# A change to a kernel

A Trainium2 kernel in raw Bass. Each change is traced through the code before it is run; then its result is given, and at the end why.

## The inputs

From the reference program:

~~~python
D_MODEL = 1024
BATCH = 1
SEQ = 2048
DEPTH = 2
DEC_BATCH = 1
DEC_SEQ = 64
PAST_LEN = 2048
CHUNK = 64
HEAD_DIM = 64
QBLK = 128
BRANCH_W = D_MODEL // 2
H_A = BRANCH_W // HEAD_DIM
A_BACK_CHUNKS = 8
A_WINDOW = A_BACK_CHUNKS * CHUNK
A_REL_CLIP = 128
H_B = BRANCH_W // HEAD_DIM
FORGET_BIAS_INIT = 4.0
H_C = BRANCH_W // HEAD_DIM
KV_C = max(1, H_C // 4)
C_WINDOW = 128
C_BACK_CHUNKS = C_WINDOW // CHUNK
H_D = BRANCH_W // HEAD_DIM
H_IDX = 4
D_IDX = 64
TOPK_MAX = 256
NUM_BUCKETS = 32
T5_MAX_DISTANCE = 128
NORM_EPS = 1e-6
NEG_INF = -1e30
N_AB = DEPTH - DEPTH // 2
N_CD = DEPTH // 2
D_A = H_A * HEAD_DIM
D_B = H_B * HEAD_DIM
D_C = H_C * HEAD_DIM
D_D = H_D * HEAD_DIM
D_MIX = D_A + D_B
AB_SIZES = (D_A, D_A, D_A, D_A, D_B, D_B, D_B, D_B, H_B)
CD_SIZES = (D_C, KV_C * HEAD_DIM, KV_C * HEAD_DIM, D_C, D_D, HEAD_DIM, HEAD_DIM, H_IDX * D_IDX, D_IDX, H_IDX, D_D)
P_AB = sum(AB_SIZES)
P_CD = sum(CD_SIZES)
kernel_name = 'hybrid_chunk_stream_encoder_step'
~~~

The reference program's inputs, by name, type and shape:

~~~text
x_prompt: float32 [1, 2048, 1024]
x_sample: float32 [1, 64, 1024]
cache_a_k: float32 [1, 1, 512, 8, 64]
cache_a_v: float32 [1, 1, 512, 8, 64]
cache_b_k: float32 [1, 1, 2048, 8, 64]
cache_b_v: float32 [1, 1, 2048, 8, 64]
cache_b_logf: float32 [1, 1, 2048, 8]
cache_c_k: float32 [1, 1, 128, 2, 64]
cache_c_v: float32 [1, 1, 128, 2, 64]
cache_d_k: float32 [1, 1, 2048, 64]
cache_d_v: float32 [1, 1, 2048, 64]
cache_d_idx: float32 [1, 1, 2048, 64]
norm_g: float32 [2, 1024]
w_in_ab: float32 [1, 1024, 4104]
b_forget: float32 [1, 8]
a_rel_table: float32 [1, 257, 8]
w_out_ab: float32 [1, 1024, 1024]
w_in_cd: float32 [1, 1024, 2756]
sinks_c: float32 [1, 8]
w_out_cd: float32 [1, 1024, 1024]
t5_table: float32 [32, 16]
final_g: float32 [1024]
~~~

## The kernel

This version passes the check below. Parts that the changes do not touch are left out, as marked.

~~~python
import numpy as np
import concourse.bass as bass
from concourse import mybir
from contextlib import ExitStack
F32 = mybir.dt.float32
BF16 = mybir.dt.bfloat16
F32R = mybir.dt.float32r
I32 = mybir.dt.int32
ALU = mybir.AluOpType
ACT = mybir.ActivationFunctionType
AX = mybir.AxisListType
P = 128
D = 1024
KT = D // P
SEQ = 2048
NB = SEQ // P + 1
LAST = NB - 1
OWN = 64
ROWS = NB * P
HD = 64
PAIR = 2 * HD
HALF = D // 2
BANK = 512
CHUNK_TILES = BANK // P
TOPK = 256
NIDX = 4
RC = -(-ROWS // BANK)
TW = 448
TUNITS = HALF // P * RC
VW_W = 2 * HD + HD + NIDX
KC_U, KD_U, QI_U = 0, RC, 2 * RC
QG2_UNITS = 2 * TUNITS + 2 * NB
NEG = -1e30
LOWEST = -3.0e38
EPS = 1e-6
FIRST_SEL = 2
N_SIGN = 6
SEL_BLOCKS = [*range(FIRST_SEL + 1, NB - N_SIGN + 1), FIRST_SEL, *range(NB - N_SIGN + 1, NB)]
# ... lines 39 to 49 left out
def rows_of(ap):
    return ap.rearrange("(b p) c -> p b c", p=P)
class Ctx:
    pass
def allocate(nc, stack, prefix):
    sems = []
    def give_back():
        nc.clear_and_free_semaphores(sems)
# ... lines 58 to 63 left out
    def sem(name):
        sems.append(nc.alloc_semaphore(f"{prefix}_{name}"))
        return sems[-1]
    return sb, ps, sem
class BiasTiles:
    def __init__(self, nc, d, sb, ps, sem):
# ... lines 70 to 83 left out
        self.loaded, self.lines, self.rel, self.stored, self.flipped, self.kept, self.out = (sem(n) for n in (
# ... lines 85 to 89 left out
    def load(self, sp):
        d = self.d
        sp.dma_start(self.rev[:], d.a_rev).then_inc(self.loaded, 16)
        sp.dma_start(self.t5[:], d.t5_t).then_inc(self.loaded, 16)
        sp.dma_start(self.mask[:], d.mask_a).then_inc(self.loaded, 16)
        sp.dma_start(self.flip[:], d.flip).then_inc(self.loaded, 16)
    def move(self, sp):
        d, (LA, LT) = self.d, self.lengths
        sp.wait_ge(self.lines, 2 + len(d.t5_runs))
        sp.dma_start(d.line_a, self.line_a).then_inc(self.stored, 16)
        sp.dma_start(d.line_t, self.line_t[:]).then_inc(self.stored, 16)
        sp.wait_ge(self.rel, 1)
        sp.dma_start(d.line_d, self.line_d).then_inc(self.stored, 16)
        sp.wait_ge(self.stored, 48)
# ... lines 104 to 112 left out
    def reverse(self, pe, n):
        k, h, c0, c1 = self.pieces[n]
        if n == 0:
            pe.wait_ge(self.loaded, 64)
# ... lines 117 to 122 left out
    def draw(self, dve):
        nc, H, line_t, t5 = self.nc, self.H, self.line_t, self.t5
        dve.wait_ge(self.loaded, 64)
# ... lines 126 to 132 left out
    def keep(self, dve, n):
        k, h, c0, c1 = self.pieces[n]
        dve.wait_ge(self.flipped, n + 1)
        dst, src = self.tile[k][:, h, c0:c1], self.bank[n % 4][:, 0:c1 - c0]
        by_tile = lambda ap: ap.rearrange("p (t c) -> p t c", c=P)
        if k == 0:
            self.nc.vector.tensor_tensor(dst, src, self.mask[:, c0:c1], ALU.add).then_inc(self.kept, 1)
# ... lines 140 to 142 left out
        else:
            self.nc.vector.tensor_copy(dst, src).then_inc(self.kept, 1)
def first_norm(nc, d, h_hi, h_lo, wf, bf):
    with ExitStack() as st:
        sb, ps, sem = allocate(nc, st, "norm1")
# ... lines 148 to 163 left out
        G = KT // CHUNK_TILES
# ... lines 165 to 168 left out
        with nc.Block() as block:
# ... lines 170 to 208 left out
            def _(pool):
# ... lines 210 to 212 left out
                def leave(b):
                    pool.wait_ge(rounded, b + 1)
                    rows = slice(b * P, (b + 1) * P)
# ... lines 216 to 230 left out
            def _(pe):
                pe.wait_ge(consts, 32)
                for b in range(NB):
                    pe.wait_ge(scaled, b + 1)
                    for q in range(G):
# ... lines 236 to 238 left out
                        for k in range(CHUNK_TILES):
                            f = (q * CHUNK_TILES + k) * P
# ... lines 241 to 245 left out
            def _(dve):
# ... lines 247 to 253 left out
                for b in range(NB):
# ... lines 255 to 258 left out
                    for q in range(G):
                        u = b * G + q
                        dve.wait_ge(turned, u + 1)
                        ks = slice(q * CHUNK_TILES, (q + 1) * CHUNK_TILES)
                        nc.vector.tensor_tensor(h[b % 2][:, ks, :],
                                                pT[u % 4][:].rearrange("p (k n) -> p k n", k=CHUNK_TILES),
                                                g[:, ks].unsqueeze(2).broadcast_to([P, CHUNK_TILES, P]),
                                                ALU.mult).then_inc(kept, 1)
                    for n in pieces_behind(b):
                        tiles.keep(dve, n)
def group_units(kind):
# ... lines 270 to 275 stand in the diff
    NU = len(units)
    ring = Ring(NU, len(pA))
    turns = len(groups) // 2
    def load(sp):
        with sp.Fori(0, passes) as i:
# ... lines 281 to 287 stand in the diff
        with pe.Fori(0, passes) as i:
# ... lines 289 to 296 stand in the diff
                        w = min(BANK, ROWS - r * BANK)
                        last = nc.tensor.matmul(pA[s][:, 0:w], W[j % 2][:, k, c * P:(c + 1) * P],
                                                hT[:, k, r * BANK:r * BANK + w], start=(k == 0), stop=(k == KT - 1))
                    else:
                        last = nc.tensor.matmul(pA[s][:, 0:w], hT[:, k, r * P:(r + 1) * P],
                                                W[j % 2][:, k, 0:w], start=(k == 0), stop=(k == KT - 1))
                last.then_inc(mm, 1)
                if u == NU - 1 or units[u + 1][0] != j:
                    pe.wait_ge(mm, i * NU + u + 1)
                    pe.sem_inc(w_free[j % 2], 1)
    def evacuate(eng, mine, scalar):
        for s in mine:
            eng.sem_inc(ev[s], 1)
        if scalar:
            for s in range(2):
                eng.sem_inc(stored[s], 16)
        with eng.Fori(0, passes) as i:
            for u, (j, n, c, r) in enumerate(units):
                w = BANK if groups[j][0] == "T" else groups[j][1]
                s = ring.slot(u)
                if s in mine:
                    eng.wait_ge(mm, i * NU + u + 1)
                    eng.wait_ge(stored[s], ring.before(i, u) * 16 + 16)
                    if scalar:
                        nc.scalar.activation(stage[s][:, 0:w], pA[s][:, 0:w], ACT.Copy).then_inc(ev[s], 1)
                    else:
                        nc.vector.tensor_copy(stage[s][:, 0:w], pA[s][:, 0:w]).then_inc(ev[s], 1)
                if scalar:
                    eng.wait_ge(ev[s], ring.through(i, u) + 1)
                    eng.dma_start(dests[j](i, n), stage[s][:, 0:w]).then_inc(stored[s], 16)
        if scalar:
            for s in range(2):
                eng.wait_ge(stored[s], passes * ring.per_pass[s] * 16 + 16)
    return load, multiply, evacuate
def project_semaphores(sem, banks=2):
    return ([sem(f"w_in{j}") for j in range(2)], [sem(f"w_free{j}") for j in range(2)],
            sem("products"), [sem(f"staged{s}") for s in range(banks)], [sem(f"stored{s}") for s in range(2)],
            sem("passed_sp"))
def project_ab(nc, d, h_hi, h_lo, wf, bf):
    GW = BANK // 2
    PASSES, GROUPS = 2, 4 * HALF // GW
    with ExitStack() as st:
        sb, ps, sem = allocate(nc, st, "ab")
        raw = sb("W_raw", [P, KT, GW])
        W_hi = [sb(f"W_hi{j}", [P, KT, GW], F32R) for j in range(2)]
        W_lo = [sb(f"W_lo{j}", [P, KT, GW], F32R) for j in range(2)]
# ... lines 343 to 352 left out
        raw_in, rounded, split, mm, passed_sp, passed_dve = (sem(n) for n in (
            "raw_in", "w_rounded", "w_split", "products", "passed_sp", "passed_dve"))
        nf_split, nf_out = sem("nf_split"), sem("nf_out")
        w_free = [sem(f"w_free{j}") for j in range(2)]
        ev = [sem(f"staged{s}") for s in range(2)]
        stored = [sem(f"stored{s}") for s in range(2)]
        chunks = [(c, min(BANK, ROWS - c)) for c in range(0, ROWS, BANK)]
        units = []
        for j in range(GROUPS):
            mine = [(c, r) for c in range(GW // P) for r in range(RC)] if j < GROUPS // 2 else [(0, b) for b in range(NB)]
# ... lines 363 to 365 left out
        turns = GROUPS // 2
        PREFETCH = 2
        def dest(i, j, n):
            kind, half = j // 2, j % 2
            if kind < 2:
                return (d.q1, d.k1)[kind][bass.ds(i, 1), half * (GW // P * RC) + n].rearrange("g p c -> (g p) c")
            return (d.gate1, d.v1)[kind - 2][bass.ds(i, 1), n * P:(n + 1) * P, half * GW:(half + 1) * GW
# ... lines 373 to 380 left out
        def round_group(act, i, j):
            act.wait_ge(raw_in, i * (GROUPS * 16) + j * 16 + 16)
            act.wait_ge(w_free[j % 2], i * turns + j // 2 + 1)
# ... lines 384 to 388 left out
        def evacuate(eng, mine, scalar, prepare):
            for s in mine:
                eng.sem_inc(ev[s], 1)
            if scalar:
                for s in range(2):
                    eng.sem_inc(stored[s], 16)
            prepare(eng, 0, 0)
            with eng.Fori(0, PASSES) as i:
                for u, (j, n, c, r) in enumerate(units):
                    w = TW if j < GROUPS // 2 else GW
                    s = ring.slot(u)
                    if s in mine:
                        eng.wait_ge(mm, i * NU + u + 1)
                        eng.wait_ge(stored[s], ring.before(i, u) * 16 + 16)
                        if scalar:
                            nc.scalar.activation(stage[s][:, 0:w], pA[s][:, 0:w], ACT.Copy).then_inc(ev[s], 1)
                        else:
                            nc.vector.tensor_copy(stage[s][:, 0:w], pA[s][:, 0:w]).then_inc(ev[s], 1)
                    if scalar:
                        eng.wait_ge(ev[s], ring.through(i, u) + 1)
                        eng.dma_start(dest(i, j, n), stage[s][:, 0:w]).then_inc(stored[s], 16)
                    if n == PREFETCH:
                        prepare(eng, i + (j + 1) // GROUPS, (j + 1) % GROUPS)
            if scalar:
                for s in range(2):
                    eng.wait_ge(stored[s], PASSES * ring.per_pass[s] * 16 + 16)
        with nc.Block() as block:
            @block.sync
            def _(sp):
                def load(at, i, j):
                    if not isinstance(at, int) or at > 0:
                        sp.wait_ge(split, at)
                        sp.sem_inc(passed_sp, 1)
                    src = d.w_ab[bass.ds(i * GROUPS + j, 1)].rearrange("g (k p) c -> p (g k) c", p=P)
                    sp.dma_start(raw[:], src).then_inc(raw_in, 16)
# ... lines 424 to 453 left out
            def _(pe):
                for k in range(2):
                    pe.sem_inc(w_free[k], 1)
# ... lines 457 to 465 left out
                with pe.Fori(0, PASSES) as i:
                    for u, (j, n, c, r) in enumerate(units):
# ... lines 468 to 470 left out
                        pe.wait_ge(ev[s], ring.before(i, u) + 1)
                        if j < GROUPS // 2:
                            w = min(TW, ROWS - r * TW)
                            cols, rows = slice(c * P, (c + 1) * P), slice(r * TW, r * TW + w)
# ... lines 475 to 480 left out
                        last.then_inc(mm, 1)
                        if u == NU - 1 or units[u + 1][0] != j:
                            pe.wait_ge(mm, i * NU + u + 1)
                            pe.sem_inc(w_free[j % 2], 1)
# ... lines 485 to 520 left out
HEADS = 8
GROUP = BANK // P
# ... lines 523 to 613 left out
def attention_by_keys(nc, d, caches, q_src, k_src, v_src, ck_src, cv_src, out_dst):
# ... lines 615 to 621 left out
    with ExitStack() as st:
        sb, ps, sem = allocate(nc, st, "attAB")
# ... lines 624 to 626 left out
        NST = 3
# ... lines 628 to 670 left out
        def item_loads(sp, h, n):
# ... lines 672 to 676 left out
            elif h:
                sp.wait_ge(q_split, h)
            src = (k_src, q_src, ck_src)[n](h)
            for half in (slice(0, HD), slice(HD, P)):
# ... lines 681 to 684 left out
                sp.dma_start(dst, src).then_inc(raw_in[m % 2], 16)
        def forget_loads(sp, h):
# ... lines 687 to 689 left out
            for dst, src in ((k_b[j][FORGET:AUX, 0:SEQ], d.nf[0, :, g, 0:SEQ]),
                             (k_b[j][FORGET:AUX, SEQ:ROWS], d.nf[1, :, g, SEQ:ROWS]),
                             (c_b[j][FORGET:AUX, :], d.nf[1, :, g, 0:SEQ])):
                sp.dma_start(dst.bitcast(F32), src).then_inc(forget_in[j], 16)
# ... lines 694 to 717 left out
        def split_queries(dve, h):
# ... lines 719 to 723 left out
            nc.vector.scalar_tensor_tensor(q_a[j][HD:P, :], raw[m % 2][HD:P, 0:ROWS], HD ** -0.5,
                                           q_a[j][HD:P, :].bitcast(F32), ALU.mult, ALU.subtract).then_inc(q_split, 1)
# ... lines 726 to 742 left out
        with nc.Block() as block:
            @block.sync
            def _(sp):
                sp.dma_start(ident[:], d.ident).then_inc(ident_in, 16)
                for h in range(NH):
                    if kinds[h] == "A":
                        bias_loads(sp, h)
                    for n in range(ITEMS):
                        item_loads(sp, h, n)
                        if h == 0 and n == 1:
                            for dst, src in ((identb, d.identb), (tri, d.tri), (tri_t, d.tri_t)):
                                sp.dma_start(dst[:], src).then_inc(consts, 16)
# ... lines 755 to 787 left out
            def _(pe):
# ... lines 789 to 794 left out
                def maximum(m):
# ... lines 796 to 798 left out
                    if m == 0 or plan.units[plan.maxima[m - 1][0]][0] != h:
                        pe.wait_ge(k_split, 2 * h + 1)
                        pe.wait_ge(q_split, h + 1)
# ... lines 802 to 844 left out
                def scores(c):
# ... lines 846 to 852 left out
                    for x, (t, i0, n, at) in enumerate(pieces):
                        hi, lo, ks = operands(h, blocks[0], t)
                        w = plan.wide[u]
                        cols = slice((blocks[0] + i0) * P, (blocks[0] + i0) * P + n * w)
# ... lines 857 to 919 left out
            def _(act):
                def exponent(c):
# ... lines 922 to 925 left out
                    src = p_t[c % 2] if kind_of(c) == "B" else s_t[c % NST]
                    nc.scalar.activation(pt[c % NPT][:, 0:w], src[:, 0:w], ACT.Exp).then_inc(exped, 1)
# ... lines 928 to 954 left out
            def _(dve):
                def reduce(m):
# ... lines 957 to 959 left out
                    out, src = mx[u % 2][:, i, nth:nth + 1], p_s[g % 3][:, 0:n * P]
                    h, blocks = plan.units[u]
                    if kinds[h] == "B":
                        nc.vector.tensor_reduce(out, src, AX.X, ALU.max).then_inc(s_free, 1)
# ... lines 964 to 1069 left out
class BlockPlan:
    def __init__(self, kind, n_cache):
# ... lines 1072 to 1113 left out
        turns = lambda b: range(-(-self.tiles[b] // CHUNK_TILES)) if kind == "D" else range(0)
# ... lines 1115 to 1159 left out
def attention_by_blocks(nc, d, kind, q_first, key_srcs, out_dst):
# ... lines 1161 to 1167 left out
    NRAW, NPT, NST, NMASK, NES = 4, 4, 3, 3, 8
    with ExitStack() as st:
        sb, ps, sem = allocate(nc, st, "att" + kind)
# ... lines 1171 to 1181 left out
        q_raw = [sb(f"q_raw{k}", [P, HEADS, P]) for k in range(NRAW)]
# ... lines 1183 to 1219 left out
        q_in = [sem(f"q_in{k}") for k in range(NRAW)]
# ... lines 1221 to 1227 left out
        def key_loads(sp, m):
            g, n = items[m]
            own, cached = key_srcs(g)[0:2]
            for half in (slice(0, HD), slice(HD, P)):
                if n == 1:
                    sp.dma_start(raw[m][half, :], cached).then_inc(raw_in[m], 16)
                else:
                    sp.dma_start(raw[m][half, :].rearrange("p (r c) -> p r c", c=BANK), own).then_inc(raw_in[m], 16)
        def query_loads(eng, b):
            c = plan.block[b]
            if b >= NRAW:
                eng.wait_ge(q_split, b - NRAW + 1)
                eng.wait_ge(q_copied, b - NRAW + 1)
            for half in (slice(0, HD), slice(HD, P)):
                for odd in range(2):
                    src = d.qg2[q_first:q_first + TUNITS].rearrange("(c r) p n -> r p c n", r=RC)[
                        c // CHUNK_TILES, odd * HD:(odd + 1) * HD, :, c % CHUNK_TILES * P:(c % CHUNK_TILES + 1) * P]
                    dst = q_raw[b % NRAW][half].rearrange("p (c o) n -> p c o n", o=2)[:, :, odd, :]
                    eng.dma_start(dst, src).then_inc(q_in[b % NRAW], 16)
        def mask_loads(sp, b):
# ... lines 1248 to 1253 left out
            src = d.adm2[:, (1 - c) * P:2 * P] if c < FIRST_SEL else d.select[c, :, 0:w]
            sp.dma_start(msk[b % NMASK][:, 0:w], src).then_inc(mask_in[b % NMASK], 16)
# ... lines 1256 to 1272 left out
        with nc.Block() as block:
# ... lines 1274 to 1304 left out
            def _(pool):
                own = {}
                def prepare(b):
# ... lines 1308 to 1313 left out
                    nc.gpsimd.tensor_tensor(q_a[s][HD:P], q_raw[b % NRAW][HD:P], q_a[s][HD:P].bitcast(F32), ALU.subtract
                                            ).then_inc(q_split, 1)
                    pool.wait_ge(q_split, b + 1)
# ... lines 1317 to 1367 left out
            def _(pe):
# ... lines 1369 to 1392 left out
                def fill(f):
# ... lines 1394 to 1396 left out
                    if f == plan.fills_of[u][0]:
                        pe.wait_ge(q_split, b + 1)
# ... lines 1399 to 1503 left out
            def _(act):
# ... lines 1505 to 1509 left out
                def round_queries(b):
                    act.wait_ge(q_in[b % NRAW], 64 * (b // NRAW + 1))
                    if b >= NQ:
                        act.wait_ge(t_done, chunks_of_block(b - NQ)[-1] + 1)
                    nc.scalar.activation(q_a[b % NQ][:], q_raw[b % NRAW][:], ACT.Copy).then_inc(q_rounded, 1)
                    nc.scalar.activation(q_b[b % NQ][:], q_raw[b % NRAW][0:AUX], ACT.Copy, scale=only_q[:, 0:1]).then_inc(q_copied, 1)
# ... lines 1516 to 1534 left out
                def exponent(c):
# ... lines 1536 to 1541 left out
                    src = s_t[plan.biased[c] % NST] if plan.by_dve[c] else p_t[c % 2]
                    w = GROUP * plan.wide[plan.units[plan.chunks[c][0]][0]]
                    nc.scalar.activation(pt[c % NPT][:, 0:w], src[:, 0:w], ACT.Exp).then_inc(exped, 1)
# ... lines 1545 to 1581 left out
            def _(dve):
# ... lines 1583 to 1594 left out
                def reduce(f):
# ... lines 1596 to 1599 left out
                    for m in parts:
                        _, i, nth, a, n, is_near, at = plan.parts[m]
                        h = x * GROUP + i
                        if is_near and kind == "D":
                            if m == plan.parts_of[u][-1] - GROUP + 1:
                                dve.wait_ge(near_q, b + 1)
                            src = near[b % 2][:, h, (2 - n) * P:2 * P]
                        elif is_near:
                            src = bias[:, h, (2 - n) * P:2 * P]
                        else:
                            if m == plan.parts_of[u][0]:
                                dve.wait_ge(mask_in[b % NMASK], 16 * (b // NMASK + 1))
                            src = msk[b % NMASK][:, a * P:(a + n) * P]
# ... lines 1613 to 1617 left out
                def negate(u):
                    nths = 1 + max(plan.parts[m][2] for m in plan.parts_of[u])
                    hi, lo = (shift[u % 2][:, :, SHIFT + x:SHIFT + x + 1] for x in range(2))
                    cols = mx[u % 2][:, :, 0:nths] if kind == "D" else mx[u % 2][:, :, 0:2]
# ... lines 1622 to 1624 left out
                    nc.vector.tensor_reduce(nm[u % 2][:, :, 0:1], cols, AX.X, ALU.max, negate=True).then_inc(negated, 1)
                    nc.vector.tensor_reduce(nm[u % 2][:, :, 1:2].bitcast(F32R), cols, AX.X, ALU.max).then_inc(negated, 1)
                    if u >= 2:
                        dve.wait_ge(row_turned, u - 1)
                    nc.vector.tensor_reduce(hi, cols, AX.X, ALU.max, negate=True).then_inc(negated, 1)
# ... lines 1630 to 1632 left out
                def add_bias(c):
# ... lines 1634 to 1641 left out
                    if kind == "C":
                        src = bias_t[:, n, hs, 0:w]
                    elif n < 2:
                        dve.wait_ge(near_k, b + 1)
                        src = near_t[b % 2][:, n, hs, 0:w]
                    else:
                        dve.wait_ge(mask_kept, plan.masks_before[b + 1])
                        src = msk_t[b % 2][:, t * P:t * P + w].unsqueeze(1).broadcast_to([P, GROUP, w])
                    view = lambda ap: ap[:, 0:GROUP * w].rearrange("p (h n) -> p h n", n=w)
                    nc.vector.tensor_tensor(view(s_t[y % NST]), view(p_t[c % 2]), src, ALU.add).then_inc(t_biased, 1)
# ... lines 1652 to 1709 left out
def mix_out(nc, d, tag, o_dram, gate_of, w_dram, x_dram, g_dram, hT, rows_dram):
    final = hT is None
    with ExitStack() as st:
        sb, ps, sem = allocate(nc, st, tag)
# ... lines 1714 to 1727 left out
        NRAW = len(raw)
# ... lines 1729 to 1731 left out
        G = KT // CHUNK_TILES
# ... lines 1733 to 1735 left out
        consts, fixed, passed_sp = sem("consts"), sem("fixed"), sem("passed_sp")
        w_rounded, w_split = sem("w_rounded"), sem("w_split")
        w_in = [sem(f"w_in{k}") for k in range(NRAW)]
        (rows_in, x_in, sig, gated, mixed, m_turned, m_rounded, m_kept, multiplied, added, squared, varied, rooted, normed,
         h_turned, h_kept, stored) = ([sem(f"{n}{k}") for k in pair] for n in (
# ... lines 1741 to 1767 left out
        with nc.Block() as block:
            @block.sync
            def _(sp):
                def weights():
                    for k in range(KT):
                        sp.dma_start(raw[k % NRAW][:], w_dram[k * P:(k + 1) * P, :]).then_inc(w_in[k % NRAW], 16)
                def load(n, s):
# ... lines 1775 to 1779 left out
                    sp.sem_inc(passed_sp, 1)
# ... lines 1781 to 1787 left out
                def load_x(n, s):
                    rows = bass.ds((n * 2 + s) * P, P)
                    sp.wait_ge(normed[s], n)
                    sp.sem_inc(passed_sp, 1)
                    sp.wait_ge(stored[s], n * 16)
                    sp.sem_inc(passed_sp, 1)
# ... lines 1794 to 1798 left out
            def _(act):
# ... lines 1800 to 1812 left out
                def lead(n, s):
                    if is_first(n, s):
# ... lines 1815 to 1817 left out
                        for k in range(KT):
                            if k == KT - 4:
                                round_mixed(0, 0)
                            act.wait_ge(w_in[k % NRAW], 16 * (k // NRAW + 1))
# ... lines 1822 to 1826 left out
                def trail(n, s):
# ... lines 1828 to 1830 left out
                    if final:
                        act.wait_ge(stored[s], n * 16)
                    else:
                        act.dma_start(rows_dram[bass.ds((n * 2 + s) * P, P), :], x[s][:]).then_inc(stored[s], 16)
# ... lines 1835 to 1837 left out
                    if final:
                        act.wait_ge(h_kept[s], n + 1)
                        act.dma_start(rows_dram[bass.ds((n * 2 + s) * P, P), :], xn[s][:]).then_inc(stored[s], 16)
                in_turn(act, lead, trail)
                act.wait_ge(stored[0], (LAST // 2 + 1) * 16)
                act.wait_ge(stored[1], (LAST // 2) * 16)
# ... lines 1844 to 1862 left out
            def _(pe):
# ... lines 1864 to 1876 left out
                def multiply(n, s):
                    pe.wait_ge(m_kept[s], n * G + G)
                    pe.wait_ge(added[s], n * G)
                    for q in range(G):
                        if is_first(n, s) and q == 1:
                            lead(0, 1)
                        for k in range(KT):
                            if is_first(n, s) and q == 0:
                                pe.wait_ge(w_split, k + 1)
                            out, cols = pY[s * G + q][:], slice(q * BANK, (q + 1) * BANK)
# ... lines 1887 to 1907 left out
            def _(dve):
# ... lines 1909 to 1924 left out
                def keep_mixed(n, s):
                    for q in range(G):
                        dve.wait_ge(m_rounded[s], n * G + q + 1)
                        ks = slice(q * CHUNK_TILES, (q + 1) * CHUNK_TILES)
                        nc.vector.tensor_tensor(m_lo[s][:, ks, :], pM[q][:].rearrange("p (k n) -> p k n", k=CHUNK_TILES),
                                                m_hi[s][:, ks, :].bitcast(F32), ALU.subtract).then_inc(m_kept[s], 1)
                def keep_normed(n, s):
                    for q in range(G):
                        dve.wait_ge(h_turned[s], n * G + q + 1)
                        ks = slice(q * CHUNK_TILES, (q + 1) * CHUNK_TILES)
                        nc.vector.tensor_tensor(hT[:, ks, bass.ds((n * 2 + s) * P, P)],
                                                pH[q][:].rearrange("p (k n) -> p k n", k=CHUNK_TILES),
                                                g[:, ks].unsqueeze(2).broadcast_to([P, CHUNK_TILES, P]),
                                                ALU.mult).then_inc(h_kept[s], 1)
                def trail(n, s):
# ... lines 1940 to 1950 left out
                    elif not is_first(n, s):
# ... lines 1952 to 1955 left out
def project_index(nc, d, hT):
    with ExitStack() as st:
        sb, ps, sem = allocate(nc, st, "ix")
        W = [sb("W0", [P, KT, BANK]), sb("W1", [P, KT, VW_W])]
        stage = [sb(f"stage{s}", [P, BANK]) for s in range(2)]
        pA = [ps(f"pA{s}") for s in range(2)]
        sems = project_semaphores(sem)
        with nc.Block() as block:
            load, multiply, evacuate = project(
                nc, sems, hT, W, pA, stage, 1, [("T", BANK), ("N", VW_W)],
                lambda i, j: (d.w_idx, d.w_vw)[j].rearrange("(k p) c -> p k c", p=P),
                [lambda i, n: d.kq[n], lambda i, b: d.vw[b * P:(b + 1) * P, :]])
# ... lines 1968 to 1975 left out
def index_scores(nc, d, sc):
    with ExitStack() as st:
        sb, ps, sem = allocate(nc, st, "is")
        wi = sb("wi", [P, NB, NIDX])
        adm = sb("adm", [P, P])
        q_raw = [sb(f"q_raw{k}", [P, NIDX, P]) for k in range(2)]
        q2 = [sb(f"q2_{k}", [P, NIDX, P], F32R) for k in range(2)]
        k_raw = sb("k_raw", [P, RC * BANK])
        kp_hi, ks_hi = sb("kp_hi", [P, ROWS], F32R), sb("ks_hi", [P, SEQ], F32R)
        kp_lo, ks_lo = sb("kp_lo", [P, ROWS], F32R), sb("ks_lo", [P, SEQ], F32R)
        rl = [sb(f"relu{k}", [P, BANK]) for k in range(3)]
        pD = [ps(f"pD{k}") for k in range(4)]
        loaded, dots, relud, summed, masked = (sem(n) for n in ("loaded", "dots", "relud", "summed", "masked"))
        k_in, k_rounded, k_split, q_rounded, q_split, cleared = (sem(n) for n in (
            "k_in", "k_rounded", "k_split", "q_rounded", "q_split", "cleared"))
        q_in = [sem(f"q_in{k}") for k in range(2)]
        units = []
        for n, b in enumerate(SEL_BLOCKS):
            for h in range(NIDX):
                for a in range(0, b + 1, CHUNK_TILES):
                    w = min(CHUNK_TILES, b + 1 - a)
                    units.append((n, h, a, w, h == NIDX - 1 and a + w == b + 1))
        first_of = {}
        last_of = {}
        for u, (n, h, a, w, e) in enumerate(units):
            first_of.setdefault(n, u)
# ... lines 2002 to 2033 stand in the diff
                for u, (n, h, a, w, _) in enumerate(units):
                    b = SEL_BLOCKS[n]
                    if u == first_of[n]:
                        pe.wait_ge(k_split, 1 if b < LAST else 2)
                        pe.wait_ge(q_split, n + 1)
                    if u >= 4:
                        pe.wait_ge(relud, u - 3)
                    kh, kl = (kp_hi, kp_lo) if b < LAST or a == LAST else (ks_hi, ks_lo)
                    ks = slice(a * P, (a + w) * P)
                    out = pD[u % 4][:, 0:w * P]
                    nc.tensor.matmul(out, q2[n % 2][:, h, :], kh[:, ks], start=True, stop=False)
# ... lines 2045 to 2050 stand in the diff
            def _(act):
                def queries(n):
                    act.wait_ge(q_in[n % 2], (n // 2 + 1) * 16 * 2 * NIDX)
                    if n >= 2:
                        act.wait_ge(dots, last_of[n - 2] + 1)
                    nc.scalar.activation(q2[n % 2][:], q_raw[n % 2][:], ACT.Copy).then_inc(q_rounded, 1)
                def round_keys(m):
# ... lines 2058 to 2063 stand in the diff
                    if u == first_of[n]:
                        if n + 1 < NSEL:
                            queries(n + 1)
                        if n == 2:
                            round_keys(1)
                    act.wait_ge(dots, u + 1)
                    if u >= 3:
                        act.wait_ge(summed, u - 2)
                    nc.scalar.activation(rl[u % 3][:, 0:w * P], pD[u % 4][:, 0:w * P], ACT.Relu).then_inc(relud, 1)
            @block.vector
            def _(dve):
                def queries(n):
                    dve.wait_ge(q_in[n % 2], (n // 2 + 1) * 16 * 2 * NIDX)
                    dve.wait_ge(q_rounded, n + 1)
                    lo = slice(HD, PAIR)
                    nc.vector.tensor_tensor(q2[n % 2][lo], q_raw[n % 2][lo], q2[n % 2][lo].bitcast(F32), ALU.subtract
                                            ).then_inc(q_split, 1)
                def split_keys(m):
                    dve.wait_ge(k_in, (m + 1) * 32)
                    dve.wait_ge(k_rounded, m + 1)
                    hi, lo, w = keys[m]
                    nc.vector.tensor_tensor(lo[0:HD], k_raw[0:HD, 0:w], hi[0:HD].bitcast(F32), ALU.subtract
                                            ).then_inc(k_split, 1)
                split_keys(0)
                queries(0)
                dve.wait_ge(loaded, 32)
                for u, (n, h, a, w, end) in enumerate(units):
                    b = SEL_BLOCKS[n]
                    dst = sc[n][:, a * P:(a + w) * P]
                    weight = wi[:, b, h:h + 1]
                    if u == first_of[n]:
                        if n + 1 < NSEL:
                            queries(n + 1)
                        if n == 2:
                            split_keys(1)
                    dve.wait_ge(relud, u + 1)
# ... lines 2100 to 2105 left out
                    if end:
                        dve.wait_ge(summed, u + 1)
                        diag = sc[n][:, b * P:(b + 1) * P]
                        nc.vector.tensor_tensor(diag, diag, adm[:], ALU.add).then_inc(masked, 1)
def top_k(nc, d, sc, sem, sb):
# ... lines 2111 to 2127 left out
    out = [sc[n][:].bitcast(BF16)[:, 0:(b + 1) * P] for n, b in enumerate(SEL_BLOCKS)]
# ... lines 2129 to 2137 left out
    widths = [(b + 1) * P for b in SEL_BLOCKS]
# ... lines 2139 to 2254 left out
    def take_sides(act, n):
# ... lines 2256 to 2259 left out
        elif n >= 2:
# ... lines 2261 to 2266 left out
    def send(sp, n):
        sp.wait_ge(outed, n + 1)
        sp.dma_start(d.select[SEL_BLOCKS[n], :, 0:widths[n]], out[n]).then_inc(sent, 16)
    return search, signs, masks, set_widths, take_sides, leave, send, sent
def project_cd(nc, d, hT, sc):
    with ExitStack() as st:
        sb, ps, sem = allocate(nc, st, "cd")
        W = [sb(f"W{j}", [P, KT, BANK]) for j in range(2)]
        stage = [sb(f"stage{s}", [P, BANK]) for s in range(2)]
        BANKS = 8
        pA = [ps(f"pA{s}") for s in range(BANKS)]
        sems = project_semaphores(sem, BANKS)
        w_in, w_free, mm, ev, stored, passed_sp = sems
        w_view = lambda j: d.w_cd[j].rearrange("(k p) c -> p k c", p=P)
        search, signs, masks, set_widths, take_sides, leave, send, sent = top_k(nc, d, sc, sem, sb)
        groups = [("T", BANK), ("T", BANK), ("N", BANK), ("N", BANK)]
        last_of = {TUNITS - 1: 0, 2 * TUNITS - 1: 1}
        rows = d.qg2.rearrange("u p c -> (u p) c")
        STEPS, LEAD, PACE, EARLY, TILES = 32, 4, 0.56, 4, 6
        in_step = [[] for _ in range(STEPS)]
        in_mask = [[] for _ in range(NSEL + 1)]
        u = 0
        while int(LEAD + u * PACE) < STEPS:
# ... lines 2290 to 2295 left out
        for n, b in enumerate(SEL_BLOCKS):
            tiles += b + 1
            while u < QG2_UNITS and tiles >= TILES:
                in_mask[n + 1].append(u)
                u += 1
                tiles -= TILES
        in_mask[NSEL] += range(u, QG2_UNITS)
        with nc.Block() as block:
            _, multiply, _ = project(nc, sems, hT, W, pA, stage, 1, groups, None, None)
            @block.sync
# ... lines 2306 to 2312 stand in the diff
                    if u in last_of:
                        load(last_of[u] + 2)
                load(0)
                load(1)
                for s in range(STEPS):
                    for u in in_step[s]:
                        store(u)
                for u in in_mask[0]:
# ... lines 2321 to 2325 left out
                for s in range(2):
                    sp.wait_ge(stored[s], QG2_UNITS // 2 * 16)
# ... lines 2328 to 2330 left out
            def _(act):
                for bank in range(BANKS):
                    act.sem_inc(ev[bank], 1)
                def evacuate(u):
                    act.wait_ge(mm, u + 1)
                    if u >= 2:
                        act.wait_ge(stored[u % 2], u // 2 * 16)
                    w = ROWS - (RC - 1) * BANK if u < 2 * TUNITS and u % RC == RC - 1 else BANK
                    scale = HD ** -0.5 if u < 2 * TUNITS else 1.0
                    nc.scalar.activation(stage[u % 2][:, 0:w], pA[u % BANKS][:, 0:w], ACT.Copy, scale=scale
                                         ).then_inc(ev[u % BANKS], 1)
# ... lines 2342 to 2363 left out
def t5_runs():
    half, exact, far = 16, 8, 128
    rel = np.arange(384) - 255
    n = np.abs(rel)
    large = exact + (np.log(np.maximum(n, 1).astype(np.float32) / np.float32(exact))
                     / np.float32(np.log(far / exact)) * np.float32(half - exact)).astype(np.int32)
    bucket = np.where(rel > 0, half, 0) + np.where(n < exact, n, np.minimum(large, half - 1))
    cuts = [0] + [m for m in range(1, 384) if bucket[m] != bucket[m - 1]] + [384]
    return [(a, b, int(bucket[a])) for a, b in zip(cuts[:-1], cuts[1:])]
def encoder_step(nc, d):
    d.t5_runs = t5_runs()
    def units_of(units, first, rows):
        return units[bass.ds(first, RC), rows].rearrange("r p c -> p r c")
    def half(j):
        return slice(j * HD, (j + 1) * HD)
# ... lines 2379 to 2387 left out
    cols = lambda h: slice(h % HEADS * HD, (h % HEADS + 1) * HD)
    attention_by_keys(nc, d, {"A": d.cache_a_k.shape[1] // P, "B": SEQ // P},
                      lambda h: units_of(d.q1[h // HEADS], h % HEADS // 2 * RC, half(h % 2)),
# ... lines 2391 to 2414 left out
def kernel(**inputs):
# ... lines 2416 to 2442 left out
    cols = _np.concatenate([_np.arange(g * HALF, (g + 1) * HALF) for g in (0, 1, 3, 2, 4, 5, 7, 6)])
# ... lines 2444 to 2448 left out
    qc, kc, vc, gc, qd, kd, vd, qi, ki, wi, gd = [w[:, s:e] for s, e in zip(cut[:-1], cut[1:])]
# ... lines 2450 to 2468 left out
    adm = _np.where(low & (key >= P // 2), NEG, 0.0).astype(_np.float32)
# ... lines 2470 to 2497 left out
    y, logf, k1, v1, kq, vw = (r.results[0]["t_" + n] for n in outs)
# ... lines 2499 to 2507 left out
    kq = rows_first(kq)
# ... lines 2509 to 2517 left out
~~~

## The check

Each version is built for the chip and then run in the instruction-level simulator with its race detector on. The run must end, and the outputs must be finite and agree with the reference within bounds. A version can fail by a data race, a semaphore race, a deadlock, NaN or inf, wrong values, a read of memory that it has not written, or a refusal by the build. The simulator fills memory that was never written with NaN and refuses most reads of bytes that still belong to an earlier tile. The race detector takes semaphore waits and drains, with what follows from them, as order. Queue order serves between TensorE's matmuls and transposes, except in the row-tile case below; on another engine it does not order a compute instruction's write after an earlier compute instruction's read, whatever the distance. It also counts as data races, when nothing orders them, two engines on one PSUM bank and 32-partition quadrant, reads included; two matmuls from different row tiles of one tiling mode into one bank and quadrant; and two Pool instructions in which different Q7 cores both read or both write the same 16 partitions, the cores being counted from each operand's start partition. A wait on an engine's compute instruction covers its earlier compute instructions. Most reads of SBUF or PSUM bytes last written under another tensor's name are refused, padding included.

## Change 1, to the kernel above

~~~diff
--- before.py
+++ after.py
@@ -270,6 +270,10 @@
     if kind == "T":
         return [(c, r) for c in range(HALF // P) for r in range(RC)]
     return [(0, b) for b in range(NB)]
+def load_columns(sp, W, src, w_in):
+    for c in range(CHUNK_TILES):
+        cols = slice(c * P, (c + 1) * P)
+        sp.dma_start(W[:, :, cols], src[:, :, cols]).then_inc(w_in, 16)
 def project(nc, sems, hT, W, pA, stage, passes, groups, w_view, dests):
     w_in, w_free, mm, ev, stored, passed_sp = sems
     units = [(j, n, c, r) for j, (kind, _) in enumerate(groups) for n, (c, r) in enumerate(group_units(kind))]
@@ -281,7 +285,10 @@
             for j, (kind, w) in enumerate(groups):
                 sp.wait_ge(w_free[j % 2], i * turns + j // 2 + 1)
                 sp.sem_inc(passed_sp, 1)
-                sp.dma_start(W[j % 2][:, :, 0:w], w_view(i, j)).then_inc(w_in[j % 2], 16)
+                if j == 0:
+                    load_columns(sp, W[0], w_view(i, 0), w_in[0])
+                else:
+                    sp.dma_start(W[j % 2][:, :, 0:w], w_view(i, j)).then_inc(w_in[j % 2], 16)
     def multiply(pe):
         for k in range(2):
             pe.sem_inc(w_free[k], 1)
@@ -289,8 +296,10 @@
             for u, (j, n, c, r) in enumerate(units):
                 kind, w = groups[j]
                 s = ring.slot(u)
-                if n == 0:
-                    pe.wait_ge(w_in[j % 2], (i * turns + j // 2) * 16 + 16)
+                if j == 0 and r == 0:
+                    pe.wait_ge(w_in[0], 16 * (c + 1))
+                elif j and n == 0:
+                    pe.wait_ge(w_in[j % 2], 16 * (j // 2 + 1 + (0 if j % 2 else CHUNK_TILES - 1)))
                 pe.wait_ge(ev[s], ring.before(i, u) + 1)
                 for k in range(KT):
                     if kind == "T":
@@ -2002,32 +2011,31 @@
             last_of[n] = u
         keys = ((kp_hi, kp_lo, ROWS), (ks_hi, ks_lo, SEQ))
         place = {(n, h, a): u for u, (n, h, a, w, e) in enumerate(units)}
+        halves = (slice(0, HD), slice(HD, PAIR))
+        def query_loads(eng, n, into):
+            b = SEL_BLOCKS[n]
+            c = b % CHUNK_TILES * P
+            for half in into:
+                for h in range(NIDX):
+                    u = QI_U + h // 2 * RC + b // CHUNK_TILES
+                    eng.dma_start(q_raw[n % 2][half, h, :], d.kq[u, halves[h % 2], c:c + P]).then_inc(q_in[n % 2], 16)
         with nc.Block() as block:
             @block.sync
             def _(sp):
-                halves = (slice(0, HD), slice(HD, PAIR))
                 ki = d.kq[KD_U:KD_U + RC, HD:PAIR]
                 for half in halves:
                     sp.dma_start(k_raw[half].rearrange("p (r c) -> p r c", c=BANK), ki.rearrange("r p c -> p r c")
                                  ).then_inc(k_in, 16)
-                sp.dma_start(wi[:], rows_of(d.vw)[:, :, 3 * HD:VW_W]).then_inc(loaded, 16)
-                sp.dma_start(adm[:], d.adm).then_inc(loaded, 16)
-                def queries(n):
-                    b = SEL_BLOCKS[n]
-                    c = b % CHUNK_TILES * P
-                    if n >= 2:
-                        sp.wait_ge(q_split, n - 1)
-                    for half in halves:
-                        for h in range(NIDX):
-                            u = QI_U + h // 2 * RC + b // CHUNK_TILES
-                            sp.dma_start(q_raw[n % 2][half, h, :], d.kq[u, halves[h % 2], c:c + P]).then_inc(q_in[n % 2], 16)
-                queries(0)
-                queries(1)
+                for n in range(2):
+                    query_loads(sp, n, halves[0:1])
+                    if n == 0:
+                        sp.dma_start(adm[:], d.adm).then_inc(loaded, 16)
                 sp.wait_ge(k_split, 1)
                 for half in halves:
                     sp.dma_start(k_raw[half, 0:SEQ], d.cache_idx).then_inc(k_in, 16)
                 for n in range(2, NSEL):
-                    queries(n)
+                    sp.wait_ge(q_split, n - 1)
+                    query_loads(sp, n, halves)
             @block.tensor
             def _(pe):
                 pe.wait_ge(cleared, 2)
@@ -2045,6 +2053,7 @@
                     nc.tensor.matmul(out, q2[n % 2][:, h, :], kl[:, ks], start=False, stop=True).then_inc(dots, 1)
             @block.gpsimd
             def _(pool):
+                pool.dma_start(wi[:], rows_of(d.vw)[:, :, 3 * HD:VW_W]).then_inc(loaded, 16)
                 nc.gpsimd.memset(kp_lo[HD:P, :].bitcast(F32), 0.0).then_inc(cleared, 1)
                 nc.gpsimd.memset(ks_lo[HD:P, :].bitcast(F32), 0.0).then_inc(cleared, 1)
             @block.scalar
@@ -2058,6 +2067,8 @@
                     act.wait_ge(k_in, (m + 1) * 32)
                     hi, lo, w = keys[m]
                     nc.scalar.activation(hi[:], k_raw[:, 0:w], ACT.Copy).then_inc(k_rounded, 1)
+                for n in range(2):
+                    query_loads(act, n, halves[1:2])
                 round_keys(0)
                 queries(0)
                 for u, (n, h, a, w, _) in enumerate(units):
@@ -2306,7 +2317,10 @@
             def _(sp):
                 def load(j):
                     sp.wait_ge(w_free[j % 2], j // 2 + 1)
-                    sp.dma_start(W[j % 2][:], w_view(j)).then_inc(w_in[j % 2], 16)
+                    if j == 0:
+                        load_columns(sp, W[0], w_view(0), w_in[0])
+                    else:
+                        sp.dma_start(W[j % 2][:], w_view(j)).then_inc(w_in[j % 2], 16)
                 def store(u):
                     sp.wait_ge(ev[u % BANKS], u // BANKS + 2)
                     sp.dma_start(rows[u * P:(u + 1) * P, :], stage[u % 2][:]).then_inc(stored[u % 2], 16)
~~~

### Trace

**Step 1. The hunks in order.**
- `load_columns` is new. It issues four DMAs, one per 128 columns of `W`, each adding 16 to the one semaphore `w_in`.
- `project.load`: group 0 goes through it into `W[0]` with `w_in[0]`. Other groups keep one DMA.
- `multiply`: group 0 waits on `w_in[0]` whenever `r == 0`. Later groups have a new threshold.
- `index_scores`: `query_loads` is hoisted and takes the issuing engine. SP issues the lower halves of `q_raw` for n = 0, 1, then both halves from n = 2. `wi` moves off SP, and `adm` goes between the query loads.
- Pool gets the `wi` DMA, adding to `loaded`, ahead of its two memsets.
- ACT gets the upper-half loads for n = 0, 1, ahead of `round_keys(0)`.
- `project_cd.load`: j == 0 also goes through `load_columns`.

**Step 2. Shapes and bytes in `load_columns`.** `CHUNK_TILES` is 512 / 128 = 4. The columns are 0:128, 128:256, 256:384 and 384:512. `W[0]` is `[P, KT, BANK]` in both callers, and the first group is `("T", BANK)` in both. The four pieces cover all 512 columns with no overlap. Source and destination are both `[128, 8, 128]`, with HBM and SBUF as their memories, so the operands are legal. Runs are 128 elements of the innermost dimension.

**Step 3. Totals on `w_in`.** Does any threshold miss its count?
- Group 0 brings `w_in[0]` to 64. The wait at c = 3 is 16 * 4 = 64.
- In `project_cd`, j = 2 adds one DMA, giving 80. Its wait is 16 * (1 + 1 + 3) = 80.
- j = 1 waits for 16 * (0 + 1 + 0) = 16 on `w_in[1]`, and j = 3 waits for 16 * (1 + 1) = 32.
- `project_index` has only j = 0 and j = 1, so the peaks are 64 and 16.

The thresholds no longer contain `i`, but both printed callers pass `passes` as 1. All final values are reachable, so the counts do not cause a hang.

**Step 4. Which columns do the group 0 matmuls read?** `group_units("T")` gives c = 0..3 outside and r = 0..4 inside (RC = ceil(2176 / 512) = 5). The stationary operand is `W[j % 2][:, k, c * P:(c + 1) * P]`. Units 0 to 4 read column block 0 after `pe.wait_ge(w_in[0], 16)`. Units 5 to 9 read block 1 after 32, units 10 to 14 block 2 after 48, and units 15 to 19 block 3 after 64. The intent is that 16 means piece 0 has landed, 32 means pieces 0 and 1, and so on.

**Step 5. Does 16 mean piece 0 has landed?** SP first waits on `w_free[0]`, then issues pieces 0, 1, 2 and 3 inside the loop with nothing between them: the body is only `sp.dma_start(W[:, :, cols], src[:, :, cols]).then_inc(w_in, 16)`. All four are in flight together on one semaphore. Each has 128 partitions, so 16 DMA engines each post one increment per piece as their own share ends.

The Trainium skill's DMA page, under the reason for increments of 16, says that two DMAs in flight on one semaphore can let a wait for 16 pass before the first has landed, because the other's early engines fill the count. It reports stale partitions from exactly that. Issuing all four from SP does not help: the same page says DMAs on one issuing queue are not ordered in completion, only each engine's own share being covered by its strongly ordered increment.

A concrete case: engines 0 to 7 finish pieces 0 and 1 while engines 8 to 15 have finished neither. The semaphore reads 8 + 8 = 16, the PE wait passes, and unit 0 reads columns 0:128 on partitions whose bytes have not been written. Increments of different DMAs can meet the wait. The next waits, 32 and 48, have the same defect. Only 64 is sound for this group, since nothing else adds to `w_in[0]` before it.

**Step 6. Could something else order piece 0 before the matmul?** PE also waits on `ev[s]`, which the evacuating engine supplies with its initial `sem_inc`, and that has nothing to do with the load. `hT` comes from an earlier block. The only link from SP's pieces to PE is `w_in[0]`, so no other edge closes the gap. This happens in `project_index`, and again in `project_cd` through `load(0)`.

**Step 7. Contrast with j = 2 in `project_cd`.** The reload of `W[0]` waits for `w_free[0]`, which PE raises after `mm` reaches the last unit of group 0. By then PE has passed 64. The load therefore starts from a settled 64, and the wait for 80 has only one DMA that can satisfy it. That place is sound.

**Step 8. `q_in` shared by two queues.** For n = 0, SP adds 4 × 16 and ACT adds 4 × 16, making 128. The waits are `(n // 2 + 1) * 16 * 2 * NIDX` = 128. Every increment is needed, so order between queues does not matter. For n = 2, SP waits `q_split >= 1`; DVE raises it after its own `q_in[0]` wait and after `q_rounded >= 1`, which follows ACT's wait. So both waiters have passed 128 before new increments begin, and `q_raw[0]` has been read by both engines. A late one, n = 13, waits for 12, which is `queries(11)` on the same buffer. Sound.

**Step 9. ACT's prologue.** ACT issues the n = 0, 1 upper halves before any wait, so nothing it waits for holds them back. The destinations `q_raw[n][64:128, h, :]` are disjoint from SP's lower halves. `halves[h % 2]` picks the source rows as before. The second key load still waits on `k_split >= 1` and `k_in` goes 32, then 64.

**Step 10. `loaded` and Pool.** `adm` from SP and `wi` from Pool give 32, and DVE waits for 32 before reading either. This is a plain fp32 copy, legal from Pool, and the memsets touch other tensors. `clear_and_free` sees a fully waited semaphore.

**Step 11. Weighing.** Query, mask and index-weight moves close. The intermediate waits on `w_in[0]` do not: increments of four concurrent DMAs can meet the wait for 16, whichever data has landed. The consequence is also an unordered read of `W[0]`, but the cause, and the form a detector would name first, is the ambiguous wait. It is present on every schedule, at the first column wait in `project_index`. The forecast is a semaphore race, with a data race on `W0` as the alternative label.

Verdict before the run: it fails with a semaphore race (chance of passing: 6 in 100).

### Result

The version failed with a semaphore race.

~~~text
SemaphoreRace: PE (I-18712) waits for semaphore $100 ix_w_in0 >= 16, which can be met by SP (I-18693) (incremented it to 16) and also by SP (I-18696) (incremented it to 64): on hardware the wait may pass after either.
~~~

## Trying a fix

Step 5 found this fault. Semaphore $100 is `ix_w_in0`; PE I-18712 waits for 16, and SP I-18693 and I-18696 are two of the four unordered `load_columns` DMAs that share it. A repair needs one semaphore per column piece, in `project_index` and `project_cd` alike.

~~~diff
--- before.py
+++ after.py
@@ -274,5 +274,5 @@
     for c in range(CHUNK_TILES):
         cols = slice(c * P, (c + 1) * P)
-        sp.dma_start(W[:, :, cols], src[:, :, cols]).then_inc(w_in, 16)
+        sp.dma_start(W[:, :, cols], src[:, :, cols]).then_inc(w_in[c + 1 if c else 0], 16)
 def project(nc, sems, hT, W, pA, stage, passes, groups, w_view, dests):
     w_in, w_free, mm, ev, stored, passed_sp = sems
@@ -287,5 +287,5 @@
                 sp.sem_inc(passed_sp, 1)
                 if j == 0:
-                    load_columns(sp, W[0], w_view(i, 0), w_in[0])
+                    load_columns(sp, W[0], w_view(i, 0), w_in)
                 else:
                     sp.dma_start(W[j % 2][:, :, 0:w], w_view(i, j)).then_inc(w_in[j % 2], 16)
@@ -298,7 +298,7 @@
                 s = ring.slot(u)
                 if j == 0 and r == 0:
-                    pe.wait_ge(w_in[0], 16 * (c + 1))
+                    pe.wait_ge(w_in[c + 1 if c else 0], 16)
                 elif j and n == 0:
-                    pe.wait_ge(w_in[j % 2], 16 * (j // 2 + 1 + (0 if j % 2 else CHUNK_TILES - 1)))
+                    pe.wait_ge(w_in[j % 2], 16 * (j // 2 + 1))
                 pe.wait_ge(ev[s], ring.before(i, u) + 1)
                 for k in range(KT):
@@ -339,5 +339,5 @@
     return load, multiply, evacuate
 def project_semaphores(sem, banks=2):
-    return ([sem(f"w_in{j}") for j in range(2)], [sem(f"w_free{j}") for j in range(2)],
+    return ([sem(f"w_in{j}") for j in range(1 + CHUNK_TILES)], [sem(f"w_free{j}") for j in range(2)],
             sem("products"), [sem(f"staged{s}") for s in range(banks)], [sem(f"stored{s}") for s in range(2)],
             sem("passed_sp"))
@@ -2319,5 +2319,5 @@
                     sp.wait_ge(w_free[j % 2], j // 2 + 1)
                     if j == 0:
-                        load_columns(sp, W[0], w_view(0), w_in[0])
+                        load_columns(sp, W[0], w_view(0), w_in)
                     else:
                         sp.dma_start(W[j % 2][:], w_view(j)).then_inc(w_in[j % 2], 16)
~~~

Pieces 0 to 3 now count on `w_in[0]`, `w_in[2]`, `w_in[3]` and `w_in[4]`, so each wait for 16 has one possible source. Group 2 raises `w_in[0]` from 16 to 32, after `w_free[0]`, and its wait is 32. Three more semaphores per call are the new cost, with a small risk of passing the limit. A fault hidden in the moved `wi` or query loads is the other risk; their totals of 32 and 128 look sound. Chance of passing: 88 in 100.

The patched version failed with a semaphore race.

~~~text
SemaphoreRace: SP (I-19301) increments semaphore 100:is_loaded from 16 to 32 and is not ordered after Pool (I-21116)'s wait for it >= 16, which can be met by Pool (I-19973) (incremented it to 16) and also by this update: on hardware the wait may pass after either.
~~~

### A second try, on top of the first

The first fault is gone: the run is past the column waits of `project_index`, and one that it hid now shows in `index_scores`. SP I-19301, the `adm` load, raises `is_loaded` from 16 to 32. Pool I-19973 is the `wi` load, which brought it to 16. No printed Pool line waits for 16, so I-21116 is likely a wait that the build adds for Pool's own DMA. Either load can meet it, and nothing orders `adm` after it. Step 10 weighed only DVE's wait for 32. The change set this off by moving `wi` to Pool on a shared semaphore. A repair must give `wi` its own. `q_in` is shared by SP and ACT too, so ACT's loads get their own as well.

~~~diff
--- before.py
+++ after.py
@@ -1999,4 +1999,6 @@
             "k_in", "k_rounded", "k_split", "q_rounded", "q_split", "cleared"))
         q_in = [sem(f"q_in{k}") for k in range(2)]
+        q_up = [sem(f"q_up{k}") for k in range(2)]
+        wi_in = sem("wi_in")
         units = []
         for n, b in enumerate(SEL_BLOCKS):
@@ -2013,5 +2015,5 @@
         place = {(n, h, a): u for u, (n, h, a, w, e) in enumerate(units)}
         halves = (slice(0, HD), slice(HD, PAIR))
-        def query_loads(eng, n, into):
+        def query_loads(eng, n, into, landed):
             b = SEL_BLOCKS[n]
             c = b % CHUNK_TILES * P
@@ -2019,5 +2021,5 @@
                 for h in range(NIDX):
                     u = QI_U + h // 2 * RC + b // CHUNK_TILES
-                    eng.dma_start(q_raw[n % 2][half, h, :], d.kq[u, halves[h % 2], c:c + P]).then_inc(q_in[n % 2], 16)
+                    eng.dma_start(q_raw[n % 2][half, h, :], d.kq[u, halves[h % 2], c:c + P]).then_inc(landed[n % 2], 16)
         with nc.Block() as block:
             @block.sync
@@ -2028,5 +2030,5 @@
                                  ).then_inc(k_in, 16)
                 for n in range(2):
-                    query_loads(sp, n, halves[0:1])
+                    query_loads(sp, n, halves[0:1], q_in)
                     if n == 0:
                         sp.dma_start(adm[:], d.adm).then_inc(loaded, 16)
@@ -2036,5 +2038,5 @@
                 for n in range(2, NSEL):
                     sp.wait_ge(q_split, n - 1)
-                    query_loads(sp, n, halves)
+                    query_loads(sp, n, halves, q_in)
             @block.tensor
             def _(pe):
@@ -2054,5 +2056,5 @@
             @block.gpsimd
             def _(pool):
-                pool.dma_start(wi[:], rows_of(d.vw)[:, :, 3 * HD:VW_W]).then_inc(loaded, 16)
+                pool.dma_start(wi[:], rows_of(d.vw)[:, :, 3 * HD:VW_W]).then_inc(wi_in, 16)
                 nc.gpsimd.memset(kp_lo[HD:P, :].bitcast(F32), 0.0).then_inc(cleared, 1)
                 nc.gpsimd.memset(ks_lo[HD:P, :].bitcast(F32), 0.0).then_inc(cleared, 1)
@@ -2060,5 +2062,6 @@
             def _(act):
                 def queries(n):
-                    act.wait_ge(q_in[n % 2], (n // 2 + 1) * 16 * 2 * NIDX)
+                    act.wait_ge(q_up[n % 2], 16 * NIDX)
+                    act.wait_ge(q_in[n % 2], (n // 2 * 2 + 1) * 16 * NIDX)
                     if n >= 2:
                         act.wait_ge(dots, last_of[n - 2] + 1)
@@ -2069,5 +2072,5 @@
                     nc.scalar.activation(hi[:], k_raw[:, 0:w], ACT.Copy).then_inc(k_rounded, 1)
                 for n in range(2):
-                    query_loads(act, n, halves[1:2])
+                    query_loads(act, n, halves[1:2], q_up)
                 round_keys(0)
                 queries(0)
@@ -2085,5 +2088,6 @@
             def _(dve):
                 def queries(n):
-                    dve.wait_ge(q_in[n % 2], (n // 2 + 1) * 16 * 2 * NIDX)
+                    dve.wait_ge(q_up[n % 2], 16 * NIDX)
+                    dve.wait_ge(q_in[n % 2], (n // 2 * 2 + 1) * 16 * NIDX)
                     dve.wait_ge(q_rounded, n + 1)
                     lo = slice(HD, PAIR)
@@ -2098,5 +2102,6 @@
                 split_keys(0)
                 queries(0)
-                dve.wait_ge(loaded, 32)
+                dve.wait_ge(loaded, 16)
+                dve.wait_ge(wi_in, 16)
                 for u, (n, h, a, w, end) in enumerate(units):
                     b = SEL_BLOCKS[n]
~~~

Each load semaphore in `index_scores` now has one issuing engine, so a wait for Pool's own 16 has one source. DVE waits for 16 on both `loaded` and `wi_in`. `q_up` ends at 64; `q_in` holds 64 after n = 0 and 192 after n = 2, which the new thresholds match. Three more semaphores are the added cost. A fault in the column pieces of `project_cd`, not yet reached, is the remaining risk. Chance of passing: 88 in 100.

The patched version passed the check.

The pass bears out separate piece semaphores and the split of `loaded` from `wi_in`, which keeps the piecewise loads and moved queues; not run on a chip. For the column pieces the patch cures the fault: each wait now counts only the DMA that it needs. For `loaded` it removes the reported race, but no printed line shows what Pool's wait guards, so harm from that race on a chip is not shown; DVE, the printed reader of `wi` and `adm`, waited for the full 32. That the build adds I-21116 stays a guess, since no printed Pool line holds that wait; it may also come from left-out lines. The need for `q_up` is unproven. The tries' "needs one semaphore per column piece" and "must give `wi` its own" are too strict: a wait for 64 before unit 0, or issuing each piece only after the one before it has landed, would also mend the first fault, and a semaphore of its own for `adm` the second.

## Why change 1 failed

The deciding rule is on the Trainium skill's DMA page: a wait below the full sum of the DMAs in flight on one semaphore does not show that a particular one landed. Before the change each group was a single DMA, reissued only after `w_free`.

The second fault follows the same form: an increment that a wait on DMA loads did not count is safe only if it is ordered after that wait, or after the increments that the wait counted. The `adm` increment was ordered after neither. DVE's wait for the full 32 was sound; Pool's wait for 16 was not. Before the change SP issued both loads on `loaded`, and Pool issued none on it.

For the column pieces a chip is exposed too: the page reports stale partitions on trn2 from this pattern. This kernel on a chip: not run.

The trace in hindsight. Step 5 decided the first fault, with the 8 + 8 example, and step 6 excluded any other edge. Steps 3 and 4 counted the blocks and thresholds rightly. The first message shows only the first wait in `project_index`; the same pattern in `project_cd`, and the waits for 32 and 48, were mended with it and not separately shown.

Step 10 was right about DVE but missed a Pool wait on `loaded`, and step 11 closed the index-weight move too early. The second run showed that a full count at one waiter does not clear a shared semaphore when another waits for less and the uncounted increment is ordered neither after that wait nor after the increments that it counted. Step 10's remark on `clear_and_free` rests partly on left-out lines.

To carry over. When one load is split into several DMAs on one semaphore, or loads on one semaphore move to different engines, check for every wait, also one that no printed line shows, that each increment it does not count is ordered after it or after the increments that it counts. Where that does not hold, use a separate semaphore, or, for a split load such as the column pieces, wait for the full sum or add the order.
